# A change to a kernel

A Trainium2 kernel in raw Bass. Each change is traced through the code before it is run; then its result is given, and at the end why.

## The inputs

From the reference program:

~~~python
D_MODEL = 1024
BATCH = 1
SEQ = 512
DEPTH = 1
CHUNK = 64
QBLK = 128
N_MIXERS = 4
N_MEM = 256
ATT_HEADS = 16
ATT_HD = D_MODEL // ATT_HEADS
ML_HEADS = 4
ML_DK = D_MODEL // 2 // ML_HEADS
ML_DV = D_MODEL // ML_HEADS
GLA_HEADS = 4
GLA_DK = D_MODEL // 2 // GLA_HEADS
GLA_DV = D_MODEL // GLA_HEADS
GLA_RANK = 16
GLA_TAU = 16.0
XA_HEADS = 4
XA_HD = D_MODEL // XA_HEADS
D_FF = 2816
CONV_W = 3
DN_ALPHA = (2.0 * DEPTH) ** 0.25
DN_BETA = (8.0 * DEPTH) ** -0.25
LN_EPS = 1e-5
RMS_EPS = 1e-6
FOX_F_BIAS = 2.0
ML_F_BIAS = 3.0
SB_IN = 3 * D_MODEL
FOX_IN = 3 * D_MODEL + ATT_HEADS
ML_WIDTHS = [ML_HEADS * ML_DK, ML_HEADS * ML_DK, ML_HEADS * ML_DV, ML_HEADS * ML_DV, ML_HEADS, ML_HEADS]
GLA_WIDTHS = [GLA_HEADS * GLA_DK, GLA_HEADS * GLA_DK, GLA_HEADS * GLA_DV, GLA_HEADS * GLA_DV, GLA_RANK]
F32 = jnp.float32
HEAD_A = 64
N_HEADS_A = 8
C_A = N_HEADS_A * HEAD_A
R_DECAY = 64
R_ICLR = 64
R_VRES = 32
GN_EPS = HEAD_A * 1e-5
C_B = 512
C_C = 512
N_POOL_GROUPS = 4
def setup_inputs(seed=0):
    out = dict(first_inputs(seed))
    for name, value in second_inputs(seed + 1).items():
        if name != "x":
            out[name + "_2"] = value
    return out
def setup_inputs(seed=0):
    import zlib
    import numpy as np
    out = dict(_drawn_inputs(seed))
    spreads = {}
    factors = {'ffn_conv_b': 4.148,
     'rwkv_w_up_2': 28.766,
     'rwkv_a0_2': 4.333,
     'rwkv_k_k_2': 13.595,
     'rwkv_gn_b_2': 7.606,
     'rwkv_k_a_2': 2.693}
    for name, (base, spread) in spreads.items():
        noise = np.random.default_rng([zlib.crc32(name.encode()), seed]).standard_normal(out[name].shape)
        drawn = base * np.exp(spread * noise) if base else spread * noise
        out[name] = __import__('jax').numpy.asarray(drawn.astype(out[name].dtype))
    for name, factor in factors.items():
        out[name] = (out[name] * factor).astype(out[name].dtype)
    return out
~~~

## The kernel

This version passes the check below. Parts that the changes do not touch are left out, as marked.

~~~python
import numpy as np
from contextlib import ExitStack
import concourse.bass as bass
from concourse import mybir
F32 = mybir.dt.float32
F32R = mybir.dt.float32r
ALU = mybir.AluOpType
ACT = mybir.ActivationFunctionType
P = 128
SEQ = 512
MEM = 256
D = 1024
KB = D // P
HD_A = 64
PAIRS = D // P
XA_HEADS = 4
D_FF = 2816
FFB = D_FF // P
NS = SEQ // P
# ... lines 20 to 28 left out
UNIT = 8 * P
SCRATCH = 1024
STAGE_UNITS = [("sb", 38), ("wo", 8), ("mem", 2), ("xq", 8), ("xo", 8), ("up", 44), ("down", 24),
               ("rwkv", 17), ("conv", 16), ("pool", 8), ("branch", 36), ("out", 8)]
U0, _u = {}, 0
for _name, _n in STAGE_UNITS:
    U0[_name] = _u
    _u += _n
UNITS = _u
UNITS_OF = dict(STAGE_UNITS)
DOWN_UNITS = 3
RING = 4
AHEAD = 3
EXTRA = tuple(U0["up"] + n for n in range(4)) + (U0["rwkv"] + 4, U0["rwkv"] + 5)
EXTRA_PLACES = 4
XA_KEYS = [1 + 4 * h + 2 * max(h - 1, 0) for h in range(XA_HEADS)]
XA_VALUES = [2 + 4 * min(h + 2, XA_HEADS) + 2 * h for h in range(XA_HEADS)]
# ... lines 46 to 56 stand in the diff
V0, _v = {}, 0
for _name, _n in VEC_WIDTHS:
# ... lines 59 to 75 left out
QB = KB // 2
# ... lines 77 to 79 left out
def build_block(nc, w, xT, memT, vec, const, small, pool_count, outT):
    ctx = ExitStack()
    with ctx:
        def sem(name):
            return ctx.enter_context(nc.semaphore(name))
        def at(name, shape, kb, dt=F32):
            assert -2 * RING <= kb and BASE + int(kb * 1024) + 4 * int(np.prod(shape[1:])) <= nc.sbuf_usable_end, name
            return nc.alloc_sbuf_tensor_at(name, shape, dt, offset=BASE + int(kb * 1024))
        BASE = SCRATCH + 128 + 2 * RING * 1024
        w_lo = at("w_lo", [P, RING, UNIT], -2 * RING, F32R)
        stage = at("stage", [P, RING, UNIT], -2 * RING)
        w_hi = at("w_hi", [P, RING, UNIT], 2 * RING, F32R)
        H = at("H", [P, KB, SEQ], 32)
        x_hi = at("x_hi", [P, KB, SEQ], 48, F32R)
        x_lo = at("x_lo", [P, KB, SEQ], 64, F32R)
# ... lines 95 to 101 stand in the diff
        sqv = at("sqv", [P, 2, SEQ], 109.5)
        rstd = at("rstd", [P, SEQ], 113.5)
        zero = at("zero", [P, SEQ], 113.5)
        A0 = 115.5
# ... lines 106 to 113 left out
        mem_k = at("mem_k", [P, KB, MEM], A0 + 32)
        mem_v = at("mem_v", [P, MEM // P, D], A0 + 40)
# ... lines 116 to 126 stand in the diff
        k_lo = at("k_lo", [P, SEQ], A0 + 93, F32R)
        soft = [at(f"soft{h}", [P, SCORES], 80 + 5 * h) for h in range(2)]
# ... lines 129 to 185 left out
        tok = at("tok", [P, 3, CA, P], 101.5)
# ... lines 187 to 219 left out
        ps = ctx.enter_context(nc.psum_tensor("ps", [P, 8, 512], F32))
# ... lines 221 to 237 left out
        ident = C("ident")
        def unit_hi(u):
            return extra_hi[EXTRA.index(u)][:] if u in EXTRA else w_hi[:, u % RING, :]
        def unit_lo(u):
            return extra_lo[EXTRA.index(u)][:] if u in EXTRA else w_lo[:, u % RING, :]
        def unit_stage(u):
            return extra_stage[EXTRA.index(u)][:] if u in EXTRA else stage[:, u % RING, :]
        MU, VAR, ROOT2, GY, GB, ROOT = range(6)
# ... lines 246 to 251 stand in the diff
        XO_PARTS = [(k, None) for k in range(6)] + [(6, 0), (7, 0), (6, 1), (7, 1)]
# ... lines 253 to 257 left out
        HALF = [slice(0, SEQ // 2), slice(SEQ // 2, SEQ)]
        def xo_cols(n):
            half = XO_PARTS[n][1]
# ... lines 261 to 266 stand in the diff
        x_in = [sem(f"x_in{a}") for a in range(len(X_PIECES))]
        con_in = sem("con_in")
        mem_in = [sem(f"mem_in{a}") for a in range(2)]
        whi_made = sem("whi_made")
        wlo_made = sem("wlo_made")
        unit_done = sem("unit_done")
        evac = sem("evac")
        x_split = sem("x_split")
# ... lines 275 to 286 stand in the diff
        CREDIT = 2
        EACH = {"msq_made": dict(wo=1, xo=2, down=4), "var_made0": dict(wo=1, xo=2, down=2),
                "centred": dict(wo=KB, xo=2 * KB, down=2 * KB), "h_made": dict(wo=KB, xo=2 * KB, down=2 * KB),
                "ln_made": dict(wo=1, xo=2, down=4, out=2), "rstd_made": dict(wo=1, xo=2, down=4, out=2),
# ... lines 291 to 318 left out
        sb_w = sem("sb_w")
# ... lines 320 to 326 stand in the diff
        sb_o = sem("sb_o")
# ... lines 328 to 426 left out
        link_s = sem("link")
# ... lines 428 to 444 stand in the diff
                    sp.dma_start(stage[:, j, :], w[RING * i + j]).then_inc(landed[j], 16)
            for j in range(RING):
                u, extra = U0["xo"] + RING + j, U0["up"] + j
                sp.wait_ge(unit_done, u - RING + CREDIT + 1)
                sp.dma_start(stage[:, u % RING, :], w[u]).then_inc(landed[u % RING], 16)
                sp.wait_ge(xa_pv, 2 * XA_HEADS)
                sp.dma_start(unit_stage(extra), w[extra]).then_inc(extra_in[EXTRA.index(extra) % EXTRA_PLACES], 16)
            for u in range(U0["up"] + RING, U0["up"] + 2 * RING):
                sp.wait_ge(unit_done, u - 2 * RING + CREDIT + 1)
                sp.dma_start(stage[:, u % RING, :], w[u]).then_inc(landed[u % RING], 16)
            with sp.Fori(U0["up"] // RING + 2, U0["rwkv"] // RING) as i:
                for j in range(RING):
                    sp.wait_ge(unit_done, RING * i + (j - RING + CREDIT + 1))
                    sp.dma_start(stage[:, j, :], w[RING * i + j]).then_inc(landed[j], 16)
            for u in range(U0["rwkv"], U0["rwkv"] + 2 * RING):
                if u in EXTRA:
                    sp.wait_ge(unit_done, U0["rwkv"] + CREDIT)
                    sp.dma_start(unit_stage(u), w[u]).then_inc(extra_in[EXTRA.index(u) % EXTRA_PLACES], 16)
                else:
                    sp.wait_ge(unit_done, u - RING + CREDIT + 1)
                    sp.dma_start(stage[:, u % RING, :], w[u]).then_inc(landed[u % RING], 16)
            with sp.Fori(U0["rwkv"] // RING + 2, UNITS // RING) as i:
                for j in range(RING):
                    sp.wait_ge(unit_done, RING * i + (j - RING + CREDIT + 1))
                    sp.dma_start(stage[:, j, :], w[RING * i + j]).then_inc(landed[j], 16)
            for u in range(UNITS // RING * RING, UNITS):
                sp.wait_ge(unit_done, u - RING + CREDIT + 1)
# ... lines 472 to 484 left out
            sp.wait_ge(evac, EV0["out"] + KB + 1 + CREDIT + 5)
            send(1, 0, 2)
            sp.wait_ge(fin_p, 6)
            sp.wait_ge(fin_s, 2)
            send(1, 5, 3)
            sp.wait_ge(out_sent, 16 * 8)
        @block.tensor
        def _(pe):
            pe.sem_inc(unit_done, CREDIT)
            def product(out, u, slot, hi, lo, ready=None, blocks=8, k0=0, last_k=None, done=True, between=None):
                pe.wait_ge(wlo_made, 2 * u + 1)
                for k in range(blocks):
                    if k == 4:
                        pe.wait_ge(wlo_made, 2 * u + 2)
                    if between is not None and k in between:
                        between[k]()
                    if ready is not None:
                        pe.wait_ge(*ready(k))
                    if slot is None:
                        wh, wl = unit_hi(u)[:, k * P:(k + 1) * P], unit_lo(u)[:, k * P:(k + 1) * P]
                    else:
                        wh, wl = w_hi[:, slot, k * P:(k + 1) * P], w_lo[:, slot, k * P:(k + 1) * P]
                    first = k0 + k == 0
                    end = k0 + k == (blocks - 1 if last_k is None else last_k)
                    pe.matmul(out, wl, hi(k), start=first, stop=False)
                    pe.matmul(out, wh, lo(k), start=False, stop=False)
# ... lines 511 to 530 stand in the diff
                        pe.wait_ge(wlo_made, 2 * (u + n) + 2)
                    if first_k[k] == at_n:
                        pe.wait_ge(*hi_ready(k))
                    pe.matmul(ps[:, b, :], w_lo[:, slot, k * P:(k + 1) * P], hi(k), start=(k == 0), stop=False)
                    pe.matmul(ps[:, b, :], w_hi[:, slot, k * P:(k + 1) * P], hi(k), start=False, stop=False)
                    if at_n >= LAG:
                        low(at_n - LAG)
                for at_n in range(len(order) - LAG, len(order)):
                    low(at_n)
            def x_rows(k):
                return x_hi[:, k, :]
            def x_rows_lo(k):
                return x_lo[:, k, :]
# ... lines 544 to 614 stand in the diff
                for i in (3, 2, 0, 1):
                    for j in range(i + 1):
# ... lines 617 to 664 stand in the diff
                    pe.matmul(ps[:, 2 + n, :], C("mean"), norm_tile("wo", src)[:], start=True, stop=True).then_inc(sums_done, 1)
# ... lines 666 to 673 stand in the diff
                    return
                tile(n, KB - 1, hi, lo)
            def last_halves(hi, lo):
                u = U0["out"] + KB - 1
                pe.wait_ge(evac, KB - 1 + (EV0["out"] + CREDIT - 1))
                pe.wait_ge(wlo_made, 2 * u + 2)
                for half in range(2):
                    bank = 4 if half else u % 2
                    for k in range(KB):
                        if half and k == 3:
                            half_sums(0)
                        wh, wl = w_hi[:, u % RING, k * P:(k + 1) * P], w_lo[:, u % RING, k * P:(k + 1) * P]
# ... lines 686 to 689 left out
                    mm.then_inc(unit_done if half else half_tile_s, 1)
                half_sums(1)
                for half in range(2):
# ... lines 693 to 696 left out
                    for n, k in enumerate(PE_TILES):
                        pe.wait_ge(fin0_s, KB // 2 * half + k // 2 + 1)
                        pe.matmul(ps[:, ADD_BANK[half][n], HALF[0]], ident, Y[:, k, HALF[half]], start=False, stop=True).then_inc(sums_done, 1)
# ... lines 700 to 705 left out
            def tile(n, t, hi, lo, between=None):
# ... lines 707 to 713 left out
                product(ps[:, bank, :], u, u % RING, hi, lo, between=between)
            def o_rows(k):
                return o_hi[:, k, :]
            def o_rows_lo(k):
# ... lines 718 to 726 stand in the diff
                if h >= 1:
                    pe.wait_ge(xa_exp, NS * h)
                pe.wait_ge(evac, EV0["xq"] + CREDIT + 2 * h + 2)
# ... lines 730 to 747 left out
            def xa_values(h):
# ... lines 749 to 752 left out
                for d in range(2):
                    cols = slice((2 * h + d) * P, (2 * h + d + 1) * P)
                    for n, (v, p) in enumerate(((mv_lo, pT_hi), (mv_hi, pT_hi), (mv_hi, pT_lo))):
                        if d == 0 and n == 2:
                            pe.wait_ge(xa_split, XA_VALUES[h])
                        for m in range(MEM // P):
# ... lines 759 to 765 stand in the diff
                             lambda k: (x_ready, k + 1 + BEFORE["x_ready"]["wo"]))
                for d in range(2 if h else 0):
                    u = U0["xq"] + 2 * h + d
                    pe.wait_ge(evac, EV0["xq"] + 2 * h + d + CREDIT - 1)
# ... lines 770 to 780 left out
            def xo_half(t, half, between):
                u, o = U0["xo"] + t, ps[:, XO_BANK[half][t], HALF[half]]
                for k in range(KB):
                    if not half and k % 4 == 0:
                        pe.wait_ge(wlo_made, 2 * u + 1 + k // 4)
                    if k in between:
                        between[k]()
                    wh, wl = unit_hi(u)[:, k * P:(k + 1) * P], unit_lo(u)[:, k * P:(k + 1) * P]
# ... lines 789 to 791 left out
                mm.then_inc(unit_done if half else half_tile_s, 1)
# ... lines 793 to 797 left out
                tile("xo", t, o_rows, o_rows_lo)
# ... lines 799 to 851 left out
            def down_tile(t, u, bank, first=False, between=None):
                for c in range(DOWN_UNITS):
                    product(ps[:, bank, :], u + c, (u + c) % RING,
# ... lines 855 to 857 left out
                            between=between if c == DOWN_UNITS - 1 else None)
            pe.wait_ge(ff_conv, UP_BANKS + 2 * FFB - 3)
            down_tile(0, U0["down"], 0, first=True)
            pe.wait_ge(ff_conv, UP_BANKS + 2 * FFB)
            pe.wait_ge(evac, EV0["down"] + CREDIT)
            down_tile(1, U0["down"] + DOWN_UNITS, 1)
            for t in range(2, KB - 1):
                pe.wait_ge(y_made, t + (BEFORE["y_made"]["down"] + CREDIT - 1))
                down_tile(t, U0["down"] + DOWN_UNITS * t, t % 2)
# ... lines 867 to 870 left out
            def joint_early():
                for at_n, src in ((MU, acc), (VAR, acc2), (GB, acc5), (GY, acc4), (ROOT2, acc3)):
                    pe.matmul(joint_place(1, at_n), C("mean"), src[:, HALF[1]], start=at_n in (MU, GB, GY), stop=False,
                              skip_group_check=True)
# ... lines 875 to 883 left out
            def down_half(half):
                for c in range(DOWN_UNITS):
                    u = U0["down"] + DOWN_UNITS * (KB - 1) + c
                    for k in range(min(8, FFB - 8 * c)):
# ... lines 888 to 892 left out
                        wh, wl = unit_hi(u)[:, k * P:(k + 1) * P], unit_lo(u)[:, k * P:(k + 1) * P]
# ... lines 894 to 1162 left out
            def conv_blocks(j, k0, k1):
# ... lines 1164 to 1166 left out
                for k in range(k0, k1):
                    if k in (0, 4):
                        pe.wait_ge(wlo_made, 2 * u + 1 + k // 4)
                    wh, wl = w_hi[:, u % RING, k * P:(k + 1) * P], w_lo[:, u % RING, k * P:(k + 1) * P]
# ... lines 1171 to 1273 left out
            def step(n, m, b, i=0, opening=None):
# ... lines 1275 to 1282 left out
                slot = (b + 2) % RING
                for d in range(2):
                    for k in range(4):
                        kk = 4 * d + k
                        wh, wl = w_hi[:, slot, kk * P:(kk + 1) * P], w_lo[:, slot, kk * P:(kk + 1) * P]
                        hi, lo = ys_hi[:, CA * n + k, :], ys_lo[:, CA * n + k, :]
# ... lines 1289 to 1292 left out
                mm.then_inc(unit_done, 1)
# ... lines 1294 to 1304 left out
        def _(act):
            act.preload_act_table_set("sigmoid_and_others")
            act.sem_inc(evac, CREDIT)
            def split_hi(b, i=0, step=0, parts=range(2)):
                if b in EXTRA:
                    act.wait_ge(extra_in[EXTRA.index(b) % EXTRA_PLACES], 16 * (EXTRA.index(b) // EXTRA_PLACES + 1))
                else:
                    beside = len([u for u in EXTRA if u < b and u % RING == b % RING])
                    act.wait_ge(landed[b % RING], 16 * (step // RING) * i + 16 * (b // RING + 1 - beside))
                for part in parts:
                    cols = slice(part * UNIT // 2, (part + 1) * UNIT // 2)
                    act.activation(unit_hi(b)[:, cols], unit_stage(b)[:, cols], ACT.Copy).then_inc(whi_made, 1)
# ... lines 1317 to 1337 stand in the diff
                act.wait_ge(sb_turned, 2 * g + h + 1)
                act.activation(soft[h][:], scores(h)[:, 0:SCORES], ACT.Copy).then_inc(sb_soft, 1)
            def pair(g):
                u, last = PAIR_UNIT[g], g == PAIRS - 1
                for h in range(2):
                    act.wait_ge(sb_scored, 2 * g + (h + 1))
# ... lines 1344 to 1379 stand in the diff
            for g in range(PAIRS):
# ... lines 1381 to 1395 left out
            def statistics(n, both=True):
# ... lines 1397 to 1402 left out
                act.activation(ps[:, 3, :], norm_tile(n, "rstd")[:], ACT.Exp, scale=-0.5).then_inc(rstd_made, 1)
# ... lines 1404 to 1412 left out
            tiles("wo")
# ... lines 1414 to 1490 left out
            def ff_taken(t, i=0):
# ... lines 1492 to 1494 left out
                act.activation(conv[:, t % UP_BANKS, :], ps[:, t % UP_BANKS, :], ACT.Identity,
                               scale=V("ffn_conv", (4 + t % 2) * FFB + p),
# ... lines 1497 to 1584 left out
            def scaled(t):
                b = U0["rwkv"] + t
                dst = rw_rk[:, t - 1, :] if 1 <= t <= 8 else rw_vz[:, t - 9, :] if t else lora[:]
# ... lines 1588 to 1922 left out
        def _(pool):
# ... lines 1924 to 2078 left out
            def pair_lo(p, n):
                u, part, after = ((0, 0, 3), (1, 1, 1), (0, 1, 4), (1, 0, 2))[n]
                b = U0["branch"] + 3 * p
                slot, cols = (b + u) % RING, slice(part * UNIT // 2, (part + 1) * UNIT // 2)
# ... lines 2083 to 2114 left out
            for half in range(2):
                for n, k in enumerate(POOL_TILES):
                    pool.wait_ge(fin0_s, KB // 2 * half + k // 2 + 1)
# ... lines 2118 to 2124 stand in the diff
                ins.then_inc(link_s, 1)
                dve.wait_ge(link_s, chain[0])
            dve.memset(zero[:], 0.0).then_inc(zero_made, 1)
            for a, (k0, k1) in enumerate(X_PIECES):
# ... lines 2129 to 2138 stand in the diff
                link(dve.tensor_copy(m_hi[:, at_a, :], mem[:, at_a, :]))
                dve.tensor_tensor(m_lo[:, at_a, :], mem[:, at_a, :], m_hi[:, at_a, :].bitcast(F32),
                                  ALU.subtract).then_inc(m_split, 1)
            dve.wait_ge(con_in, 16)
            link(dve.memset(self_one[:, 0:SEQ - P], 0.0))
            link(dve.tensor_copy(self_one[:, SEQ - P:SEQ], ident))
            for h in range(2):
# ... lines 2146 to 2154 stand in the diff
                chain[0] += 1
                dve.tensor_tensor_scan(z, z, self_one[:, SEQ - n:SEQ][:, ::-1], 0.0, ALU.mult, ALU.add).then_inc(link_s, 1)
            def shares(h, i):
                o, n = QUERIES[i]
# ... lines 2159 to 2166 stand in the diff
                    kept(h, 2)
                    dve.wait_ge(link_s, scanned + 1)
# ... lines 2169 to 2171 left out
                    dve.wait_ge(link_s, scanned + 2)
                    shares(h, 2)
# ... lines 2174 to 2189 stand in the diff
                pair(g)
            pair(PAIRS - 1, 2)
            def tiles(n, units=1):
                dve.sem_inc(y_made, CREDIT)
                first = (U0[n] + units + CREDIT)
                for k in range(KB):
                    tile(n, k, k % 2, first + units * k)
# ... lines 2197 to 2203 stand in the diff
                total, y = ps[:, WO_ACC, :], Y[:, k, :]
                dve.wait_ge(y_made, k + (1 + CREDIT + BEFORE["y_made"][n]))
# ... lines 2206 to 2225 left out
            def scale(n, k):
# ... lines 2227 to 2243 left out
            tiles("wo")
# ... lines 2245 to 2766 left out
_INS = ["w", "xT", "memT", "vec", "const", "small", "pool_count"]
def lay_out(i):
    def in_tiles(a):
# ... lines 2770 to 2777 stand in the diff
    down = np.concatenate([down, np.zeros((KB, P, 2 * P), down.dtype)], 2)
    down = down.reshape(KB, P, DOWN_UNITS, UNIT).transpose(0, 2, 1, 3).reshape(KB * DOWN_UNITS, P, UNIT)
    win = f(i["w_in_2"])[0]
    rw = in_tiles(win[:, :2176])
    rw = np.concatenate([rw[16:], rw[:16]])
    cv = in_tiles(win[:, 2176:4224]).reshape(4, 4, P, UNIT).transpose(1, 0, 2, 3).reshape(16, P, UNIT)
    po = in_tiles(win[:, 4224:5248]).reshape(2, 4, P, UNIT).transpose(1, 0, 2, 3).reshape(8, P, UNIT)
    ga = in_tiles(win[:, 5248:]).reshape(3, 4, 2, P, UNIT)
    br = np.stack([in_tiles(b) for b in f(i["w_branch_2"])[0]])
# ... lines 2787 to 2797 stand in the diff
    vec = np.concatenate([col(i[n]) for n in (
# ... lines 2799 to 2808 left out
        np.eye(P, dtype=f32), np.full((P, P), 1.0 / D, f32), (r // HD_A == c // HD_A).astype(f32),
# ... lines 2810 to 2831 left out
~~~

## The check

Each version is built for the chip and then run in the instruction-level simulator with its race detector on. The run must end, and the outputs must be finite and agree with the reference within bounds. A version can fail by a data race, a semaphore race, a deadlock, NaN or inf, wrong values, a read of memory that it has not written, or a refusal by the build. The simulator fills memory that was never written with NaN and refuses most reads of bytes that still belong to an earlier tile.

## Change 1, to the kernel above

~~~diff
--- before.py
+++ after.py
@@ -46,11 +46,22 @@
 LAG = 4
 UP_BANKS = 4
 UP_TURN = UP_BANKS * AHEAD
-PAIR_UNIT = [2, 8, 13, 18, 23, 28, 33, 37]
-V_UNITS = [4, 6, 10, 12, 15, 17, 20, 22]
-K_UNITS = [7, 25, 27, 30, 32, 35, U0["mem"], U0["mem"] + 1]
-V_PAIRS = 4
-X_PIECES = [(0, 2), (2, 4), (4, 6), (6, 8)]
+WIDE = KB // 2
+GROUPS = D // SEQ
+V_UNITS = [[0, 1, 2, 3], [4, 6, 8, 10]]
+MV_UNITS = [[5, 7, 9, 11], [13, 14, 15, 16]]
+FIRST_Q, FIRST_K = 12, 17
+PAIR_UNIT = [18, 21, 24, 27, 30, 33, 36, 38]
+MK_PAIRS = 6
+Q_UNITS = [FIRST_Q] + PAIR_UNIT[:PAIRS - 1]
+K_UNITS = [FIRST_K] + [PAIR_UNIT[g] + (2 if g < MK_PAIRS else 1) for g in range(PAIRS - 1)]
+MK_UNITS = [PAIR_UNIT[g] + 1 for g in range(MK_PAIRS)] + [U0["mem"], U0["mem"] + 1]
+Q_TAKEN = [1] + [3 * g for g in range(1, PAIRS)]
+K_TAKEN = [2] + [3 * g + 2 if g <= MK_PAIRS else 3 * g + 1 for g in range(1, PAIRS)]
+MK_TAKEN = [3 * g + 4 for g in range(MK_PAIRS)]
+V_BANK, MV_BANK = [0, 4], [0, 4]
+Q_BANK, K_BANK = [2] + (PAIRS - 1) * [1], [3] + (PAIRS - 1) * [0]
+X_PIECES = [(0, 1), (1, 2), (2, 4), (4, 6), (6, 8)]
 VEC_WIDTHS = [("ln_g", 24), ("ln_b", 24), ("ffn_conv", 3 * 2 * FFB), ("ffn_conv_b", 2 * FFB), ("pre", 8), ("post", 8),
               ("mu", 17), ("w0", 4), ("a0", 4), ("k_k", 4), ("k_a", 4), ("r_k", 4), ("gn_w", 4), ("gn_b", 4),
               ("conv_w", 12), ("pool_scale", 4)]
@@ -95,7 +106,7 @@
         Y = at("Y", [P, KB, SEQ], 80)
         con = at("con", [P, C0["levels"]], 96)
         vcol = at("vcol", [P, VEC], 99.5)
-        self_one = at("self_one", [P, SEQ], 24)
+        self_one = at("self_one", [P, SEQ], 90)
         tmp = at("tmp", [P, 2, SEQ], 101.5)
         acc = at("acc", [P, SEQ], 105.5)
         acc2 = at("acc2", [P, SEQ], 107.5)
@@ -116,11 +127,7 @@
         m_hi = at("m_hi", [P, KB, MEM], A0 + 81, F32R)
         m_lo = at("m_lo", [P, KB, MEM], 101.5, F32R)
         mem = at("mem", [P, KB, MEM], A0 + 16)
-        mem_vT = at("mem_vT", [P, 2, MEM], 109.5)
-        q_sb = at("q_sb", [P, SEQ], A0 + 48)
-        k_sb = at("k_sb", [P, SEQ], A0 + 50)
-        vT_sb = at("vT_sb", [P, SEQ], A0 + 52)
-        v_sb = at("v_sb", [P, NS, P], A0 + 54)
+        values = [at("values0", [P, NS, SEQ], A0 + 52), at("values1", [P, NS, SEQ], 24)]
         q_hi = at("q_hi", [P, SEQ], A0 + 89, F32R)
         q_lo = at("q_lo", [P, SEQ], A0 + 91, F32R)
         k_hi = at("k_hi", [P, SEQ], A0 + 50, F32R)
@@ -246,6 +253,7 @@
         JOINT_BANK = [(2, 2, 3, 3, 0, 0), (5, 5, 6, 6, 7, 7)]
         DOWN_BANK = [4, 1]
         WO_ACC, WO_ACC2 = 7, 5
+        WO_BANKS = [1, 0, 3]
         XO_BANK = [{6: 0, 7: 1}, {6: 2, 7: 3}]
         XO_ACC, XO_ACC2 = 4, 5
         XO_MEAN, XO_VAR = [6, 4], [7, 5]
@@ -261,6 +269,7 @@
             return slice(0, SEQ) if half is None else HALF[half]
         SUM_BANK = [3, 5]
         ADD_BANK = [[2, 6, 7], [0, 1, 4]]
+        first_in = sem("first_in")
         landed = [sem(f"landed{j}") for j in range(RING)]
         extra_in = [sem(f"extra_in{j}") for j in range(EXTRA_PLACES)]
         params_in = sem("params_in")
@@ -275,12 +284,11 @@
         x_cast = sem("x_cast")
         zero_made = sem("zero_made")
         m_split = sem("m_split")
-        mv_turned = sem("mv_turned")
         mv_taken = sem("mv_taken")
         out_sent = sem("out_sent")
         EV0 = {}
         n_ev = 0
-        for name, n in (("sb", 38), ("wo", 0), ("mem", 2), ("xq", 8), ("xo", 0), ("up", 44), ("down", 0),
+        for name, n in (("sb", 22), ("wo", 0), ("mem", 2), ("xq", 8), ("xo", 0), ("up", 44), ("down", 0),
                         ("rwkv", 17), ("conv", 16), ("pool", 8), ("branch", 24), ("out", 9)):
             EV0[name] = n_ev
             n_ev += n
@@ -320,7 +328,6 @@
         sb_turned = sem("sb_turned")
         sb_soft = sem("sb_soft")
         sb_qk_lo = sem("sb_qk_lo")
-        sb_vturn = sem("sb_vturn")
         sb_v = sem("sb_v")
         sb_pv = sem("sb_pv")
         sb_ohi = sem("sb_ohi")
@@ -428,17 +435,18 @@
         block = ctx.enter_context(nc.Block())
         @block.sync
         def _(sp):
-            sp.dma_start(stage[:, 0, :], w[0]).then_inc(landed[0], 16)
+            half = UNIT // 2
+            sp.dma_start(stage[:, 0, 0:half], w[0, :, 0:half]).then_inc(first_in, 16)
             for a, (k0, k1) in enumerate(X_PIECES):
                 if a == 1:
-                    sp.dma_start(stage[:, 1, :], w[1]).then_inc(landed[1], 16)
+                    sp.dma_start(stage[:, 0, half:UNIT], w[0, :, half:UNIT]).then_inc(landed[0], 16)
+                if a > 1:
+                    sp.dma_start(stage[:, a - 1, :], w[a - 1]).then_inc(landed[a - 1], 16)
                 sp.dma_start(H[:, k0:k1, :], xT[:, k0:k1, :]).then_inc(x_in[a], 16)
             sp.dma_start(con[:], const[:, 0:C0["levels"]]).then_inc(con_in, 16)
-            sp.dma_start(stage[:, 2, :], w[2]).then_inc(landed[2], 16)
-            sp.dma_start(vcol[:], vec).then_inc(params_in, 16)
             for a in range(2):
                 sp.dma_start(mem[:, 4 * a:4 * a + 4, :], memT[:, 4 * a:4 * a + 4, :]).then_inc(mem_in[a], 16)
-            sp.dma_start(stage[:, 3, :], w[3]).then_inc(landed[3], 16)
+            sp.dma_start(vcol[:], vec).then_inc(params_in, 16)
             with sp.Fori(1, U0["xo"] // RING + 1) as i:
                 for j in range(RING):
                     sp.wait_ge(unit_done, RING * i + (j - RING + CREDIT + 1))
@@ -511,20 +519,21 @@
                     mm = pe.matmul(out, wh, hi(k), start=False, stop=end)
                 if done:
                     mm.then_inc(unit_done, 1)
-            def two_products(u, hi, lo, hi_ready, lo_ready, order=None, ahead=None, turn=0):
+            def two_products(u, hi, lo, hi_ready, lo_ready, order=None, ahead=None, banks=None):
+                banks = banks or [(u + n) % 2 for n in range(2)]
                 order = order or [(n, k) for k in range(4) for n in range(2)] + [(0, 4), (0, 5), (1, 4), (0, 6), (0, 7), (1, 5), (1, 6), (1, 7)]
                 first_n = {n: order.index((n, k)) for n, k in reversed(order)}
                 first_k = {k: order.index((n, k)) for n, k in reversed(order)}
                 def low(at_n):
                     n, k = order[at_n]
-                    b, slot = (u + n + turn) % 2, (u + n) % RING
+                    b, slot = banks[n], (u + n) % RING
                     if first_k[k] == at_n:
                         pe.wait_ge(*lo_ready(k))
                     mm = pe.matmul(ps[:, b, :], w_hi[:, slot, k * P:(k + 1) * P], lo(k), start=False, stop=(k == KB - 1))
                     if k == KB - 1:
                         mm.then_inc(unit_done, 1)
                 for at_n, (n, k) in enumerate(order):
-                    b, slot = (u + n + turn) % 2, (u + n) % RING
+                    b, slot = banks[n], (u + n) % RING
                     if ahead is not None and at_n in ahead:
                         ahead[at_n]()
                     if first_n[n] == at_n:
@@ -544,71 +553,79 @@
             pe.wait_ge(zero_made, 1)
             for n in range(3):
                 pe.matmul(ps[:, 7, :], zero[:, 0:P], zero[:], start=True, stop=True)
-            def first_hi(u, k):
-                pe.wait_ge(x_cast, k + 1)
-                pe.wait_ge(whi_made, 2 * u + k // 4 + 1)
-                pe.matmul(ps[:, 1 - u, :], w_hi[:, u, k * P:(k + 1) * P], x_hi[:, k, :], start=(k == 0), stop=False)
-            def first_w_lo(u, k):
-                pe.wait_ge(wlo_made, 2 * u + k // 4 + 1)
-                pe.matmul(ps[:, 1 - u, :], w_lo[:, u, k * P:(k + 1) * P], x_hi[:, k, :], start=False, stop=False)
-            def first_x_lo(u, k):
-                pe.wait_ge(x_split, [k0 <= k < k1 for k0, k1 in X_PIECES].index(True) + 1)
-                mm = pe.matmul(ps[:, 1 - u, :], w_hi[:, u, k * P:(k + 1) * P], x_lo[:, k, :], start=False, stop=(k == KB - 1))
-                if k == KB - 1:
-                    mm.then_inc(unit_done, 1)
-            pe.wait_ge(evac, CREDIT)
-            for k in range(2):
-                first_hi(0, k)
-                first_w_lo(0, k)
-            for k in range(2):
-                first_hi(1, k)
-                first_x_lo(0, k)
-            for k in range(2):
-                first_x_lo(1, k)
-                first_w_lo(1, k)
-            for k in range(2, KB - 1):
-                for u in range(2):
-                    first_hi(u, k)
-                    first_w_lo(u, k)
-                if k > 2:
-                    for u in range(2):
-                        first_x_lo(u, k - 1)
-            for u in range(2):
-                first_x_lo(u, KB - 2)
-                first_hi(u, KB - 1)
-                first_w_lo(u, KB - 1)
-                first_x_lo(u, KB - 1)
+            def piece_of(k):
+                return [k0 <= k < k1 for k0, k1 in X_PIECES].index(True)
+            def first_values(j):
+                u = V_UNITS[0][j]
+                for k in (2 * j, 2 * j + 1):
+                    cols = slice((k % 2) * SEQ, (k % 2 + 1) * SEQ)
+                    wh, wl = w_hi[:, u % RING, cols], w_lo[:, u % RING, cols]
+                    tok = [slice(t * P, (t + 1) * P) for t in range(NS)]
+                    pe.wait_ge(x_cast, k + 1)
+                    pe.wait_ge(whi_made, 2 * u + k % 2 + 1)
+                    for t in range(NS):
+                        pe.matmul(ps[:, V_BANK[0] + t, :], x_hi[:, k, tok[t]], wh, start=(k == 0), stop=False)
+                    pe.wait_ge(x_split, piece_of(k) + 1)
+                    for t in range(NS):
+                        pe.matmul(ps[:, V_BANK[0] + t, :], x_lo[:, k, tok[t]], wh, start=False, stop=False)
+                    pe.wait_ge(wlo_made, 2 * u + k % 2 + 1)
+                    for t in range(NS):
+                        mm = pe.matmul(ps[:, V_BANK[0] + t, :], x_hi[:, k, tok[t]], wl, start=False, stop=(k == KB - 1))
+                mm.then_inc(unit_done, 1)
+            def wide_product(u, j, hi, lo, tokens, bank):
+                for k in (2 * j, 2 * j + 1):
+                    cols = slice((k % 2) * SEQ, (k % 2 + 1) * SEQ)
+                    wh, wl = w_hi[:, u % RING, cols], w_lo[:, u % RING, cols]
+                    pe.wait_ge(wlo_made, 2 * u + k % 2 + 1)
+                    for t in range(tokens // P):
+                        o, tok = ps[:, bank + t, :], slice(t * P, (t + 1) * P)
+                        pe.matmul(o, hi[:, k, tok], wl, start=(k == 0), stop=False)
+                        pe.matmul(o, lo[:, k, tok], wh, start=False, stop=False)
+                        mm = pe.matmul(o, hi[:, k, tok], wh, start=False, stop=(k == KB - 1))
+                mm.then_inc(unit_done, 1)
+            def values_product(a, j):
+                wide_product(V_UNITS[a][j], j, x_hi, x_lo, SEQ, V_BANK[a])
+            def mem_values_product(a, j):
+                if j == 0:
+                    pe.wait_ge(sb_v, NS * a + MEM // P)
+                wide_product(MV_UNITS[a][j], j, m_hi, m_lo, MEM, MV_BANK[a])
+            for j in range(WIDE):
+                first_values(j)
+            for j in range(WIDE):
+                values_product(1, j)
+                if j == 0:
+                    pe.wait_ge(m_split, 2)
+                mem_values_product(0, j)
+            pe.wait_ge(sb_v, NS)
+            product(ps[:, Q_BANK[0], :], FIRST_Q, FIRST_Q % RING, x_rows, x_rows_lo)
+            for j in range(WIDE):
+                mem_values_product(1, j)
+            product(ps[:, K_BANK[0], :], FIRST_K, FIRST_K % RING, x_rows, x_rows_lo)
+            pe.wait_ge(con_in, 16)
+            pe.wait_ge(sb_v, GROUPS * NS)
+            pe.wait_ge(mv_taken, GROUPS * MEM // P)
             def mem_product(u, bank, at=MEM, between=None):
                 product(ps[:, bank, at:at + MEM], u, u % RING, lambda k: m_hi[:, k, :], lambda k: m_lo[:, k, :], between=between)
-            def turn_mem_v(n, bank):
-                pe.wait_ge(evac, V_UNITS[n] + 1 + CREDIT)
-                for t in range(MEM // P):
-                    mm = pe.transpose(ps[:, bank, MEM + t * P:MEM + (t + 1) * P], mem_vT[:, n % 2, t * P:(t + 1) * P], ident)
-                mm.then_inc(mv_turned, 1)
-            pe.wait_ge(con_in, 16)
             def pv(g, bank=1):
                 pe.wait_ge(sb_soft, 2 * g + 2)
-                pe.wait_ge(sb_v, g + 1)
                 for i in range(NS):
                     o, n = REGION[i]
                     for h in range(2):
-                        mm = pe.matmul(ps[64 * h:64 * h + 64, bank, SEQ - n:SEQ], v_sb[:, i, 64 * h:64 * h + 64],
+                        mm = pe.matmul(ps[64 * h:64 * h + 64, bank, SEQ - n:SEQ], values[g // QB][:, i, (g % QB) * P + 64 * h:(g % QB) * P + 64 * h + 64],
                                        soft[h][:, o:o + n], start=(i == 0), stop=(i == NS - 1), skip_group_check=True)
                 mm.then_inc(sb_pv, 1)
             def both_scores(g):
-                pe.wait_ge(evac, PAIR_UNIT[g] + CREDIT)
-                if 1 <= g <= V_PAIRS:
-                    pe.wait_ge(mv_taken, 2 * g - 1 + CREDIT)
-                for part, (k, q) in enumerate(((k_hi, q_hi), (k_hi, q_lo), (k_lo, q_hi)) if g else ((k_sb, q_sb),)):
-                    if part == 1:
-                        pe.wait_ge(sb_qk_lo, 2 * g)
+                pe.wait_ge(evac, K_TAKEN[g] + CREDIT)
+                for part, (k, q) in enumerate(((k_hi, q_hi), (k_hi, q_lo), (k_lo, q_hi))):
+                    if part:
+                        pe.wait_ge(sb_qk_lo, 2 * g + part)
                     for i in (3, 2, 0, 1):
                         o, n = QUERIES[i]
                         for h in range(2):
                             mm = pe.matmul(scores(h)[:, o:o + n], q[64 * h:64 * h + 64, i * P:(i + 1) * P],
                                            k[64 * h:64 * h + 64, 0:n], start=(part == 0 and i != 0),
-                                           stop=(part == (2 if g else 0)), skip_group_check=True)
-                            if part == (2 if g else 0) and i == 1:
+                                           stop=(part == 2), skip_group_check=True)
+                            if part == 2 and i == 1:
                                 mm.then_inc(sb_scored, 1)
             def turn_shares(g, h):
                 pe.wait_ge(sb_w, NS * (2 * g + h) + NS)
@@ -617,48 +634,26 @@
                         to, of = REGION[j][0] + (i - j) * P, QUERIES[i][0] + j * P
                         mm = pe.transpose(scores(h)[:, to:to + P], share[h][:, of:of + P], ident)
                 mm.then_inc(sb_turned, 1)
-            def turn_v(g):
-                pe.wait_ge(evac, PAIR_UNIT[g] + 1 + CREDIT)
-                for i in range(NS):
-                    mm = pe.transpose(ps[:, 0, i * P:(i + 1) * P], vT_sb[:, i * P:(i + 1) * P], ident)
-                mm.then_inc(sb_vturn, 1)
             def pair(g):
-                u = PAIR_UNIT[g]
+                u, keys = PAIR_UNIT[g], K_UNITS[g + 1]
                 both_scores(g)
-                product(ps[:, 0, :], u, u % RING, x_rows, x_rows_lo)
                 if g:
                     pe.wait_ge(sb_o, g)
-                product(ps[:, 1, :], u + 1, (u + 1) % RING, x_rows, x_rows_lo)
-                turn_shares(g, 0)
-                turn_v(g)
-                if g == 0:
-                    pe.wait_ge(m_split, 2)
-                pe.wait_ge(evac, u + 2 + CREDIT)
-                mem_product(u + 2, 1, 0)
-                def turns():
-                    pe.wait_ge(sb_soft, 2 * g + 2)
-                    if 1 <= g <= V_PAIRS:
-                        turn_mem_v(2 * g - 1, 7)
-                    if g < V_PAIRS:
-                        turn_mem_v(2 * g, 4)
-                pe.wait_ge(sb_v, g + 1)
-                product(ps[:, 0, :], u + 3, (u + 3) % RING, x_rows, x_rows_lo,
-                        between={3: lambda: turn_shares(g, 1), 7: turns})
-                if 1 <= g <= V_PAIRS:
-                    pe.wait_ge(mv_taken, 2 * g + CREDIT)
-                if g < PAIRS - 2:
-                    mem_product(u + 4, 7)
-                if g == 0:
-                    pe.wait_ge(mv_taken, 1 + CREDIT)
-                    mem_product(u + 5, 4)
-                if g < PAIRS - 2:
-                    pe.wait_ge(evac, u + 3 + CREDIT)
+                product(ps[:, Q_BANK[g + 1], :], u, u % RING, x_rows, x_rows_lo)
+                if g < MK_PAIRS:
+                    mem_product(u + 1, 0, 0)
+                    turn_shares(g, 0)
+                    pe.wait_ge(evac, MK_TAKEN[g] + CREDIT)
+                    product(ps[:, K_BANK[g + 1], :], keys, keys % RING, x_rows, x_rows_lo, between={3: lambda: turn_shares(g, 1)})
+                else:
+                    product(ps[:, K_BANK[g + 1], :], keys, keys % RING, x_rows, x_rows_lo, between={3: lambda: turn_shares(g, 0)})
+                    turn_shares(g, 1)
+                pe.wait_ge(sb_qk_lo, 2 * g + 3)
                 pv(g)
             for g in range(PAIRS - 1):
                 pair(g)
             last = PAIRS - 1
             both_scores(last)
-            product(ps[:, 0, :], U0["wo"] - 1, (U0["wo"] - 1) % RING, x_rows, x_rows_lo)
             def wo_sums():
                 for n, (made, key, src) in enumerate(((acc_made, "acc_made", "acc"), (acc2_made, "acc2_made", "acc2"))):
                     pe.wait_ge(made, KB + BEFORE[key]["wo"])
@@ -666,8 +661,9 @@
             def tiles(n, hi, lo, hi_ready, lo_ready, order=None, ahead=None, evacuated=True):
                 if evacuated:
                     pe.wait_ge(evac, EV0[n] + CREDIT)
-                two_products(U0[n], hi, lo, hi_ready, lo_ready, order, ahead, turn=int(n == "wo"))
-                for t in range(2, KB - 1):
+                banks = WO_BANKS if n == "wo" else None
+                two_products(U0[n], hi, lo, hi_ready, lo_ready, order, ahead, banks)
+                for t in range(len(banks or range(2)), KB - 1):
                     tile(n, t, hi, lo)
                 if n == "out":
                     last_halves(hi, lo)
@@ -718,9 +714,9 @@
                 return o_lo[:, k, :]
             pe.wait_ge(sb_o, last)
             tiles("wo", o_rows, o_rows_lo, lambda k: (sb_o, k + 1), lambda k: (sb_o, k + 1),
-                  [(n, k) for n in range(2) for k in range(7)] + [(0, 7), (1, 7)],
-                  {2: lambda: turn_v(last), 4: lambda: turn_shares(last, 0), 7: lambda: pe.wait_ge(sb_v, PAIRS),
-                   10: lambda: turn_shares(last, 1), 13: lambda: pv(last, 2)}, evacuated=False)
+                  [(n, k) for n in range(3) for k in range(7)] + [(n, 7) for n in range(3)],
+                  {10: lambda: turn_shares(last, 0), 14: lambda: pe.wait_ge(sb_soft, 2 * last + 1),
+                   16: lambda: turn_shares(last, 1), 18: lambda: pv(last, 2)}, evacuated=False)
             mem_product(U0["mem"], 4, between={4: wo_sums})
             mem_product(U0["mem"] + 1, 5)
             def xa_scores(h):
@@ -759,7 +755,6 @@
                             mm = pe.matmul(ps[:, 6 + d, :], v[:, m, cols], p[:, h % 2, m, :],
                                            start=(n == 0 and m == 0), stop=(n == 2 and m == MEM // P - 1))
                     mm.then_inc(xa_pv, 1)
-            pe.wait_ge(mv_taken, 8 + CREDIT)
             for h in range(XA_HEADS):
                 if h == 0:
                     two_products(U0["xq"], x_rows, x_rows_lo, lambda k: (xhi_made, k + 1 + BEFORE["xhi_made"]["wo"]),
@@ -1317,21 +1312,34 @@
             def take(dst, bank, n, width=SEQ, scale=1.0):
                 act.wait_ge(unit_done, n)
                 act.activation(dst, ps[:, bank, 0:width], ACT.Copy, scale=scale).then_inc(evac, 1)
-            split_hi(0)
+            act.wait_ge(first_in, 16)
             for k in range(KB):
-                if k == 2:
-                    split_hi(1)
+                if k < 2:
+                    if k:
+                        act.wait_ge(landed[0], 16)
+                    cols = slice(k * UNIT // 2, (k + 1) * UNIT // 2)
+                    act.activation(w_hi[:, 0, cols], stage[:, 0, cols], ACT.Copy).then_inc(whi_made, 1)
+                elif k % 2 == 0:
+                    split_hi(k // 2)
                 act.wait_ge(x_in[[k0 <= k < k1 for k0, k1 in X_PIECES].index(True)], 16)
                 act.activation(x_hi[:, k, :], H[:, k, :], ACT.Copy).then_inc(x_cast, 1)
-            split_hi(2)
-            take(q_sb[:], 1, CREDIT + 1, scale=float(HD_A) ** -0.5)
-            take(k_sb[:], 0, CREDIT + 2)
-            split_hi(3)
+            def take_q(g):
+                act.wait_ge(unit_done, Q_UNITS[g] + CREDIT + 1)
+                act.activation(q_hi[:], ps[:, Q_BANK[g], :], ACT.Copy, scale=float(HD_A) ** -0.5).then_inc(evac, 1)
+            def take_k(g):
+                take(k_hi[:], K_BANK[g], K_UNITS[g] + CREDIT + 1)
+            for u in range(RING, 16):
+                split_hi(u)
+            take_q(0)
+            split_hi(16)
+            split_hi(17)
+            split_hi(18)
+            split_hi(19)
+            take_k(0)
             act.wait_ge(params_in, 16)
             def take_mem(u, bank, at=MEM):
                 act.wait_ge(unit_done, u + CREDIT + 1)
-                dst = mem_k[:, K_UNITS.index(u), :] if u in K_UNITS else mem_vT[:, V_UNITS.index(u) % 2, :]
-                act.activation(dst, ps[:, bank, at:at + MEM], ACT.Copy).then_inc(evac, 1)
+                act.activation(mem_k[:, MK_UNITS.index(u), :], ps[:, bank, at:at + MEM], ACT.Copy).then_inc(evac, 1)
             def turned_taken(g, h):
                 if g:
                     act.wait_ge(sb_pv, g)
@@ -1344,36 +1352,22 @@
                     z = scores(h)[:, 0:SCORES]
                     act.activation(sig[h][:], z, ACT.Sigmoid).then_inc(sb_sig, 1)
                     act.activation(z, z, ACT.Sigmoid, scale=-1.0).then_inc(sb_sig, 1)
+                split_hi(PAIR_UNIT[0] + 2 + 3 * g if not last else U0["wo"] + 2)
                 if not last:
-                    split_hi(u + 2)
-                if g:
-                    act.wait_ge(sb_vturn, g)
-                take(vT_sb[:], 0, u + CREDIT + 1)
-                if last:
-                    split_hi(u + 2)
-                split_hi(u + 3)
-                if not last:
-                    act.wait_ge(unit_done, u + CREDIT + 2)
-                    act.activation(q_hi[:], ps[:, 1, :], ACT.Copy, scale=float(HD_A) ** -0.5)
-                    take(q_sb[:], 1, u + CREDIT + 2, scale=float(HD_A) ** -0.5)
+                    take_q(g + 1)
+                if g < MK_PAIRS:
+                    take_mem(u + 1, 0, 0)
                 turned_taken(g, 0)
                 if not last:
-                    take_mem(u + 2, 1, 0)
-                    split_hi(u + 4)
+                    split_hi(PAIR_UNIT[0] + 3 + 3 * g)
                 turned_taken(g, 1)
                 if last:
                     outputs(g, 2)
                     return
-                if g < PAIRS - 2:
-                    split_hi(u + 5)
-                take(k_hi[:], 0, u + CREDIT + 4)
-                if g < PAIRS - 2:
-                    take_mem(u + 4, 7)
-                if g == 0:
-                    split_hi(u + 6)
-                    take_mem(u + 5, 4)
+                if g < MK_PAIRS:
+                    split_hi(PAIR_UNIT[0] + 4 + 3 * g)
+                take_k(g + 1)
                 outputs(g, 1)
-                split_hi(PAIR_UNIT[g + 1] + 1)
             def outputs(g, bank):
                 act.wait_ge(sb_pv, g + 1)
                 act.activation(o_hi[:, g, :], ps[:, bank, :], ACT.Copy).then_inc(sb_ohi, 1)
@@ -2118,7 +2112,6 @@
                     pool.tensor_tensor(outs[:, half, 3 + n, :], H[:, k, HALF[half]], Y[:, k, HALF[half]], ALU.add).then_inc(fin_p, 1)
         @block.vector
         def _(dve):
-            dve.sem_inc(mv_taken, CREDIT)
             chain = [0]
             def link(ins):
                 chain[0] += 1
@@ -2129,10 +2122,21 @@
                 at_a = slice(k0, k1)
                 dve.wait_ge(x_cast, k1)
                 dve.tensor_tensor(x_lo[:, at_a, :], H[:, at_a, :], x_hi[:, at_a, :].bitcast(F32), ALU.subtract).then_inc(x_split, 1)
-            def mem_v_taken(n, bank):
-                dve.wait_ge(mv_turned, n + 1)
-                dve.tensor_copy(mem_v[:, :, n * P:(n + 1) * P],
-                                ps[:, bank, MEM:2 * MEM].rearrange("p (t n) -> p t n", t=2)).then_inc(mv_taken, 1)
+            def values_taken(a):
+                dve.wait_ge(unit_done, V_UNITS[a][WIDE - 1] + 1 + CREDIT)
+                for t in range(NS):
+                    dve.tensor_copy(values[a][:, t, :], ps[:, V_BANK[a] + t, :]).then_inc(sb_v, 1)
+            def mem_values_taken(a):
+                dve.wait_ge(unit_done, MV_UNITS[a][WIDE - 1] + 1 + CREDIT)
+                for t in range(MEM // P):
+                    dve.tensor_copy(mem_v[:, t, a * SEQ:(a + 1) * SEQ], ps[:, MV_BANK[a] + t, :]).then_inc(mv_taken, 1)
+            def q_low(g):
+                dve.wait_ge(evac, Q_TAKEN[g] + CREDIT)
+                dve.scalar_tensor_tensor(out=q_lo[:], in0=ps[:, Q_BANK[g], :], scalar=float(HD_A) ** -0.5, in1=q_hi[:].bitcast(F32),
+                                         op0=ALU.mult, op1=ALU.subtract).then_inc(sb_qk_lo, 1)
+            def k_low(g):
+                dve.wait_ge(evac, K_TAKEN[g] + CREDIT)
+                dve.tensor_tensor(k_lo[:], ps[:, K_BANK[g], :], k_hi[:].bitcast(F32), ALU.subtract).then_inc(sb_qk_lo, 1)
             for a in range(2):
                 at_a = slice(4 * a, 4 * a + 4)
                 dve.wait_ge(mem_in[a], 16)
@@ -2146,9 +2150,12 @@
                 for i in range(NS):
                     end = sum(QUERIES[i])
                     link(dve.memset(share[h][:, end - 1:end], 0.0))
-            def v_taken(g):
-                dve.wait_ge(sb_vturn, g + 1)
-                dve.tensor_copy(v_sb[:], ps[:, 0, :].rearrange("p (t n) -> p t n", t=NS)).then_inc(sb_v, 1)
+            for a in range(GROUPS):
+                values_taken(a)
+            mem_values_taken(0)
+            q_low(0)
+            mem_values_taken(1)
+            k_low(0)
             def kept(h, i):
                 o, n = QUERIES[i]
                 z = scores(h)[:, o:o + n][:, ::-1]
@@ -2159,8 +2166,6 @@
                 dve.tensor_tensor(share[h][:, o:o + n - 1], sig[h][:, o:o + n - 1], scores(h)[:, o + 1:o + n], ALU.mult).then_inc(sb_w, 1)
             def pair(g, bank=1):
                 for h in range(2):
-                    if h and g == PAIRS - 1:
-                        v_taken(g)
                     dve.wait_ge(sb_sig, 2 * (2 * g + h) + 2)
                     scanned = chain[0]
                     kept(h, 3)
@@ -2174,16 +2179,9 @@
                     dve.wait_ge(link_s, scanned + 4)
                     shares(h, 0)
                     shares(h, 1)
-                    if h and g < PAIRS - 1:
-                        v_taken(g)
-                if 1 <= g <= V_PAIRS:
-                    mem_v_taken(2 * g - 1, 7)
-                if g < V_PAIRS:
-                    mem_v_taken(2 * g, 4)
                 if g < PAIRS - 1:
-                    dve.wait_ge(evac, PAIR_UNIT[g] + 4 + CREDIT)
-                    dve.tensor_tensor(k_lo[:], ps[:, 0, :], k_hi[:].bitcast(F32), ALU.subtract).then_inc(sb_qk_lo, 1)
-                    dve.tensor_tensor(q_lo[:], q_sb[:], q_hi[:].bitcast(F32), ALU.subtract).then_inc(sb_qk_lo, 1)
+                    q_low(g + 1)
+                    k_low(g + 1)
                 dve.wait_ge(sb_ohi, g + 1)
                 dve.tensor_tensor(o_lo[:, g, :], ps[:, bank, :], o_hi[:, g, :].bitcast(F32), ALU.subtract).then_inc(sb_o, 1)
             for g in range(PAIRS - 1):
@@ -2197,7 +2195,7 @@
                     add(n, k, k % 2)
             def tile(n, k, j, done):
                 dve.wait_ge(unit_done, done)
-                bank = 6 if k == 2 and n != "down" else 1 - j if n == "wo" else j
+                bank = WO_BANKS[k] if n == "wo" and k < 3 else 6 if k == 2 and n != "down" else 1 - j if n == "wo" else j
                 dve.scalar_tensor_tensor(out=Y[:, k, :], in0=H[:, k, :], scalar=ALPHA, in1=ps[:, bank, :],
                                          op0=ALU.mult, op1=ALU.add).then_inc(y_made, 1)
             def add(n, k, p):
@@ -2770,8 +2768,10 @@
         k, n = a.shape
         return a.reshape(k // P, P, n // P, P).transpose(2, 1, 0, 3).reshape(n // P, P, k)
     f = lambda a: np.asarray(a)
-    sb = in_tiles(f(i["sb_win"])[0])
-    sb = np.stack([sb[0:8], sb[8:16], sb[16:24]], 1).reshape(24, P, UNIT)
+    def wide_tiles(a):
+        return a.reshape(WIDE, 2, P, GROUPS, SEQ).transpose(3, 0, 2, 1, 4).reshape(GROUPS, WIDE, P, UNIT)
+    sb = f(i["sb_win"])[0]
+    qk, values = in_tiles(sb[:, :2 * D]), wide_tiles(sb[:, 2 * D:])
     up = in_tiles(f(i["ffn_up"])[0])
     up = np.stack([up[:FFB], up[FFB:]], 1).reshape(2 * FFB, P, UNIT)
     down = in_tiles(f(i["ffn_down"])[0])
@@ -2787,11 +2787,11 @@
     br = br.reshape(3, 4, 2, P, 512).transpose(0, 1, 3, 2, 4).reshape(3, 4, 1, P, UNIT)
     br = np.concatenate([ga, br], 2).reshape(36, P, UNIT)
     first = np.zeros((UNITS_OF["sb"], P, UNIT), np.float32)
-    wkv = in_tiles(f(i["xa_wkv"])[0])
-    early = KB - UNITS_OF["mem"]
-    first[K_UNITS[:early]], first[V_UNITS] = wkv[:early], wkv[KB:]
-    first[[u for u in range(UNITS_OF["sb"]) if u not in K_UNITS + V_UNITS]] = sb
-    w = np.concatenate([first, in_tiles(f(i["mix_wo"])[0]), wkv[early:KB], in_tiles(f(i["xa_wq"])[0]),
+    wkv = f(i["xa_wkv"])[0]
+    mem_keys, mem_values = in_tiles(wkv[:, :D]), wide_tiles(wkv[:, D:])
+    first[Q_UNITS], first[K_UNITS], first[MK_UNITS[:MK_PAIRS]] = qk[:KB], qk[KB:], mem_keys[:MK_PAIRS]
+    first[V_UNITS], first[MV_UNITS] = values, mem_values
+    w = np.concatenate([first, in_tiles(f(i["mix_wo"])[0]), mem_keys[MK_PAIRS:], in_tiles(f(i["xa_wq"])[0]),
                         in_tiles(f(i["xa_wo"])[0]), up, down, rw, cv, po, br, in_tiles(f(i["w_out_2"])[0])])
     assert w.shape == (UNITS, P, UNIT)
     col = lambda a: f(a).reshape(-1, P).T
~~~

### Trace

1. The hunks in order.
   - Constants: new unit tables, banks `V_BANK=[0,4]`, `MV_BANK=[0,4]`, `Q_BANK=[2,1,1..]`, `K_BANK=[3,0,0..]`, and five `X_PIECES`.
   - SBUF: `self_one` moves to 90. `values0` sits at A0+52 and `values1` at 24. `mem_vT`, `q_sb`, `k_sb`, `vT_sb` and `v_sb` go.
   - `WO_BANKS=[1,0,3]` is new. Semaphore `first_in` is added; `mv_turned` and `sb_vturn` go. The `evac` count for "sb" in the `EV0` table becomes 22.
   - SP: unit 0 lands in two halves, and the load order changes.
   - PE: `two_products` takes `banks`. `first_values` and `wide_product` are added, and `both_scores`, `pair` and the wo tiles change.
   - ACT: `take_q`, `take_k`, `take_mem` and the split order change.
   - DVE: `values_taken`, `mem_values_taken`, `q_low` and `k_low` are added, and the bank choice in `tile` changes.
   - Host: `wide_tiles` and the weight order change.

2. Do the tables cover units 0..37 once each? V takes 0-3,4,6,8,10. MV takes 5,7,9,11,13-16. Q takes 12,18,21,24,27,30,33,36. K takes 17,20,23,26,29,32,35,37. MK takes 19,22,25,28,31,34, then 46,47. The union is 0..37 without overlap. PE consumes 0-3, then 4,5,...,11, 12, 13-16, 17, and 18,19,20 in pair 0, up to 36,37 in pair 6. The order is ascending, so counts of `unit_done` mean what they say.

3. `evac` counts on ACT: `take_q(0)`=1 and `take_k(0)`=2. Pair 0 gives q 3, mem 4, k 5, and pair 5 gives 18,19,20. Pair 6 has no mem take and gives 21,22. `Q_TAKEN[7]`=21, `K_TAKEN[6]`=20, `K_TAKEN[7]`=22 and `MK_TAKEN[5]`=19 all agree. The total of 22 equals `("sb", 22)`.

4. Loads. `first_in` reaches 16 for columns 0:512 of unit 0 and `landed[0]` reaches 16 for the rest. Unit 4 then brings `landed[0]` to 32, which is what `split_hi(4)` awaits. For a=2,3,4 SP loads units 1,2,3 into `landed[1..3]`. The splits run 0, 1, 2, 3, then 4..15, 16..19. Pair 0 makes 20,21,22 and pair 5 makes 35,36,37. Pair 6 makes 38,39 and the last makes 40. Nothing is skipped.

5. Could the ACT order stall? `split_hi(15)` precedes `take_q(0)` and needs unit 11 done, and PE reaches unit 11 with only `sb_v`>=2 and `m_split`>=2 from DVE. `split_hi(19)` precedes `take_k(0)` and needs unit 15 done, which needs `sb_v`>=6. DVE performs both `values_taken` calls before it waits on any `evac`. DVE's `q_low(0)` needs `evac` 1, and that depends only on unit 12. No cycle appears. In pair 0, `split_hi(22)` needs unit 18, issued before the shares are needed.

6. SBUF. `values0` is 4*512*4 = 8 KiB, A0+52..60, next to `k_hi` at A0+50..52. `values1` fills 24..32, between `w_hi` (8..24) and `H` (32). `self_one` is 90..92, beyond `soft1` (85..90) and inside `Y[:,5]`. That row is written by DVE itself after the last scan. What else lives in A0+56..60 is in left-out lines.

7. Opening PSUM reuse. `first_values` fills banks 0-3 and `values_product(1)` fills 4-7. `mem_values_product(0)` writes banks 0,1 after `sb_v`>=2, when those two copies are complete. Q into bank 2 and K into bank 3 follow `sb_v`>=4. `mem_values_product(1)` writes 4,5 after `sb_v`>=6. Each write is matched to its copy.

8. Later pairs. `q_low(g+1)` reads bank 1 and `k_low(g+1)` reads bank 0. PE writes bank 1 in `pv(g)` after `wait_ge(sb_qk_lo, 2 * g + 3)`. It writes banks 1 and 0 in pair g+1 only after part 2 of `both_scores` has waited for `2*(g+1)+2`. The mem keys in bank 0 are drained by `MK_TAKEN` before K. These banks lie outside the scores, so part 0 cannot touch them.

9. Does the same hold for pair 0, where q and k lie in banks 2 and 3? The definition of `scores(h)` is left out, but printed lines locate it. SCORES is 1280 columns (`soft` is spaced 5 KiB), two and a half banks per head. The earlier code placed other data in banks 0 and 1 while scores were alive, and mem data in the upper halves (`MEM:`) of 4 and 7. That leaves 2,3,lower 4 and 5,6,lower 7. The new order also makes the third wo tile, in bank 3, wait `sb_soft, 2 * last + 1` before its first matmul at index 14, which fits bank 3 holding head 0's scores.

10. Who reads banks 2 and 3 last? For bank 2, ACT in `take_q(0)` and DVE in `q_low(0)`. DVE issues `q_low(0)` before `mem_values_taken(1)`, and PE waits `mv_taken`>=4. The VectorE queue is strict FIFO, so the increments of these later copies cover `q_low(0)`, and bank 2 is free. For bank 3, ACT reads in `take_k(0)`, then DVE in `k_low(0)`: `dve.wait_ge(evac, K_TAKEN[g] + CREDIT)` and `dve.tensor_tensor(k_lo[:], ps[:, K_BANK[g], :], ...)`. That is after `mem_values_taken(1)`, so `mv_taken` does not cover it.

11. What does PE wait for before writing bank 3? `both_scores(0)` has `pe.wait_ge(evac, K_TAKEN[g] + CREDIT)`, value 4, the very event that releases `k_low(0)`. The wait on `sb_qk_lo` stands under `if part:`, so part 0 issues without it. Part 0 runs i=3,2,0,1 over both heads with `start` set for three of them and covers every score column, bank 3 included. Only part 1 waits `sb_qk_lo`>=1 and part 2 waits >=2. So PE writes and a DVE read of bank 3 are released by one semaphore value with nothing between them. The Trainium skill's PSUM page says such an overlap of TensorE write and VectorE read in one bank and quadrant raises a collision and is not arbitrated. If PE wins, `k_lo` is also wrong.

12. The remaining parts, briefly. wo tiles 0,1,2 use banks 1,0,3 on PE and DVE alike (`WO_BANKS[k]`). Bank 2 for `pv(last, 2)` follows both `sb_soft` increments. `wide_tiles` gives (group, unit, partition, two k blocks, 512 columns), which matches `wide_product`'s `(k % 2) * SEQ` columns. Operands of `q_low` have one PSUM tensor and one SBUF tensor, which is legal.

13. Weighing: the counts, loads and layout agree, and no deadlock or wrong mapping shows. The one fault is the unordered pair in bank 3 at pair 0, part 0 of `both_scores(0)` against `k_low(0)`. Both sides start from the same increment of `evac`, so an overlap is expected on ordinary timing. The remaining doubt is the unseen `scores`. The forecast is a data race in PSUM.

Verdict before the run: it fails with a data race (chance of passing: 8 in 100).

### Result

The version failed with a data race.

~~~text
PsumBankConflict: PSUM bank conflict (core 0): PE WRITE(ps) and the earlier DVE READ(ps) both use PSUM bank 3, partitions 0-31, and nothing orders them: the earlier instruction is DVE instruction #34 and engine PE is only synchronized with DVE instructions through #33.
Prior Instruction I-12103 : DVE TensorTensor wait:S[evac]>=4 out=[dt.float32r@k_lo_82_set:[[512, 128], [1, 512]]] in=[dt.float32@ps_set+1536:[[4096, 128], [1, 512]], dt.float32@k_hi_81_set:[[512, 128], [1, 512]]] op=AluOpType.subtract  update:S[sb_qk_lo]++1
Current Instruction I-815 :  PE Matmult out=[dt.float32@ps_set+1536:[[4096, 128], [1, 384]]] in=[dt.float32r@k_hi_81_set:[[512, 64], [1, 384]], dt.float32r@q_hi_79_set+256:[[512, 64], [1, 128]]] start_tensor_calc=True stop_tensor_calc=False tile_size=(64, 128) tile_position=(0, 0) 
~~~

## Trying a fix

Step 11 found it. I-815 is the first part-0 matmul of `both_scores(0)`, I-12103 is `k_low(0)` reading bank 3; #33 is the last `mem_values_taken(1)` copy, #34 `k_low(0)`. Pair 0's scores must follow `sb_qk_lo` 2; later keys use bank 0.

~~~diff
--- before.py
+++ after.py
@@ -617,4 +617,6 @@
             def both_scores(g):
                 pe.wait_ge(evac, K_TAKEN[g] + CREDIT)
+                if g == 0:
+                    pe.wait_ge(sb_qk_lo, 2)
                 for part, (k, q) in enumerate(((k_hi, q_hi), (k_hi, q_lo), (k_lo, q_hi))):
                     if part:
~~~

The second `sb_qk_lo` increment is attached to `k_low(0)`, so part 0 can write bank 3 only after that read has ended. `k_low(0)` needs `evac` from `take_k(0)`, which needs unit 17, issued earlier by PE, so no cycle arises. Counts and space are unchanged. The remaining risk is a second fault hidden behind the first, in left-out users of the moved tiles or banks. Chance of passing: 83 in 100.

The patched version passed the check.

The run confirms that the wait orders the scores behind `k_low(0)`; the patched version was not run on a chip. This cures the fault and keeps the change. It gives up the overlap of pair 0's part 0 with that read, including the i = 3 matmuls issued before bank 3 is reached. I-815 is not "the first part-0 matmul": `for i in (3, 2, 0, 1)` makes i = 2, head 0, the third.

## Why change 1 failed

The PSUM page of the Trainium skill gives the rule: a TensorE write and a VectorE read of one bank and quadrant need an ordering. Before the change pair 0 used `((k_sb, q_sb),)`, with no `k_low`, and its keys came from bank 0, outside the scores. The fault is real on a chip: for an overlap the page gives error 1004 and mostly wrong data for the reader. How often they overlap was not run.

The trace in hindsight. The forecast of the failure was right. Step 11 decided it; step 10 prepared it by showing that `mv_taken` stops short of `k_low(0)`.

Step 5 is false in "only `sb_v`>=2 and `m_split`>=2 from DVE": before unit 11, PE also waits `zero_made` 1 and `x_split` up to 5 in `first_values`, both from DVE. DVE makes them before its `evac` waits, so the conclusion of no cycle stands.

Step 9 inferred the place of `scores(h)`, whose definition is left out; the failing run confirms bank 3 for head 0. Step 6 left A0+56..60 open. The failing run does not settle it, but the patched version keeps the same SBUF layout and passed, so nothing there fails the check. The coverage that the message reports supports step 10's closing of bank 2.

To carry over. When a change makes another engine read a PSUM bank that TensorE writes later, check that TensorE's first write is ordered after that read, by the reader's own increment or by one that can come only after the read, as `mv_taken` does for `q_low(0)`. The event that releases the reader is not enough. Look especially at a first trip with its own banks and at waits that skip part 0.
